# Regrouping the Vector work of the first two FFN up-projection pairs: operand-generator steps and the low part of the third weight sum

A Trainium2 kernel in Tile, reviewed for correctness before it was run.

## The reference

~~~python
import jax, jax.numpy as jnp
from jax import lax
import numpy as np
D_MODEL = 1024
BATCH = 1
SEQ = 128
DEPTH = 1
DEC_BATCH = 1
DEC_SEQ = 512
PAST_LEN = 128
GRID_W = 64
EPS = 1e-6
CONV_W = 3
N_BRANCH = 4
D_A = 256
H_B = 4
DK_B = 64
DV_B = 64
DQK_B = H_B * DK_B
D_B = H_B * DV_B
HGRN_CHUNK = 32
H_C = 4
HD_C = 64
D_C = H_C * HD_C
NA_ROWS = 8
NA_COLS = 16
NA_QCB = NA_COLS
NA_KCB = 2 * NA_COLS
G_D = 4
D_D = 256
CHUNK_D = 128
D_FF = 2816
IN_SIZES = (D_A, D_A, D_A, DQK_B, DQK_B, DQK_B, D_B, D_B, D_C, D_C, D_C, D_D, D_D)
W_IN = sum(IN_SIZES)
IN_SPLITS = tuple(int(s) for s in np.cumsum(IN_SIZES)[:-1])
kernel_name = 'hybrid_gated_mixers_diffusion_step'
def rmsnorm(x, g):
    xf = x.astype(jnp.float32)
    y = xf * lax.rsqrt(jnp.mean(xf * xf, axis=-1, keepdims=True) + EPS)
    return (y * g.astype(jnp.float32)).astype(x.dtype)
def dwconv3(x, w, b):
    xp = jnp.pad(x, ((0, 0), (1, 1), (0, 0)))
    return xp[:, :-2] * w[0] + xp[:, 1:-1] * w[1] + xp[:, 2:] * w[2] + b
def _heads(t, n_heads):
    b, s, _ = t.shape
    return t.reshape(b, s, n_heads, -1).transpose(0, 2, 1, 3)
def _merge_heads(t):
    b, h, s, d = t.shape
    return t.transpose(0, 2, 1, 3).reshape(b, s, h * d)
def hgrn2_chunk_scan(q, k, log_f, v, s0):
    b_, h_, t_, _ = q.shape
    dv = v.shape[-1]
    nc = t_ // HGRN_CHUNK
    def chunks(a):
        return a.astype(jnp.float32).reshape(b_, h_, nc, HGRN_CHUNK, a.shape[-1])
    q, k, log_f, v = chunks(q), chunks(k), chunks(log_f), chunks(v)
    cum = jnp.cumsum(log_f, axis=3)
    tri = jnp.tril(jnp.ones((HGRN_CHUNK, HGRN_CHUNK), dtype=bool))[:, :, None]
    rel = cum[:, :, :, :, None, :] - cum[:, :, :, None, :, :]
    decay = jnp.exp(jnp.where(tri, rel, -jnp.inf))
    scores = jnp.einsum('bhctd,bhcsd,bhctsd->bhcts', q, k, decay)
    o_intra = jnp.einsum('bhcts,bhcsv->bhctv', scores, v)
    cum_end = cum[:, :, :, -1, :]
    u = jnp.einsum('bhcsd,bhcsv->bhcdv', k * jnp.exp(cum_end[:, :, :, None, :] - cum), v)
    g = jnp.exp(cum_end)
    def step(s, gu):
        g_c, u_c = gu
        return g_c[..., None] * s + u_c, s
    s_last, s_in = lax.scan(step, s0.astype(jnp.float32), (jnp.moveaxis(g, 2, 0), jnp.moveaxis(u, 2, 0)))
    s_in = jnp.moveaxis(s_in, 0, 2)
    o_inter = jnp.einsum('bhctd,bhcdv->bhctv', q * jnp.exp(cum), s_in)
    return (o_intra + o_inter).reshape(b_, h_, t_, dv), s_last
def hgrn2_bidir(q, z_f, z_b, i, g, lb_f, lb_b, norm_g, s0_f, s0_b):
    qh = _heads(jax.nn.silu(q), H_B)
    ih = _heads(i, H_B)
    def gates(z, lb):
        zf = z.astype(jnp.float32)
        lb = lb.astype(jnp.float32)
        log_f = jnp.log(lb + (1.0 - lb) * jax.nn.sigmoid(zf))
        k = (1.0 - lb) * jax.nn.sigmoid(-zf)
        return _heads(log_f, H_B), _heads(k, H_B)
    logf_f, k_f = gates(z_f, lb_f)
    logf_b, k_b = gates(z_b, lb_b)
    o_f, s_f = hgrn2_chunk_scan(qh, k_f, logf_f, ih, s0_f)
    def flip(t):
        return jnp.flip(t, axis=2)
    o_b, s_b = hgrn2_chunk_scan(flip(qh), flip(k_b), flip(logf_b), flip(ih), s0_b)
    o = o_f + flip(o_b)
    o = o * lax.rsqrt(jnp.mean(o * o, axis=-1, keepdims=True) + EPS)
    o = _merge_heads(o) * norm_g.astype(jnp.float32)
    return (o * jax.nn.silu(g.astype(jnp.float32))).astype(g.dtype), s_f, s_b
def context_attention(q, k, v):
    s = jnp.einsum('bhqd,bhkd->bhqk', q, k).astype(jnp.float32)
    p = jax.nn.softmax(s, axis=-1).astype(v.dtype)
    return jnp.einsum('bhqk,bhkd->bhqd', p, v)
def neighbourhood_attention(q, k, v, k_ctx, v_ctx, rpb):
    bsz, nh, t_len, hd = q.shape
    rows = t_len // GRID_W
    kr = min(NA_ROWS, rows)
    ncb = GRID_W // NA_QCB
    r_idx = jnp.arange(rows)
    key_rows = jnp.clip(r_idx - kr // 2, 0, rows - kr)[:, None] + jnp.arange(kr)[None, :]
    q_cols = jnp.arange(ncb)[:, None] * NA_QCB + jnp.arange(NA_QCB)[None, :]
    win_start = jnp.clip(q_cols - NA_COLS // 2, 0, GRID_W - NA_COLS)
    key_cols = (jnp.clip(jnp.arange(ncb) * NA_QCB - NA_COLS // 2, 0, GRID_W - NA_KCB)[:, None]
                + jnp.arange(NA_KCB)[None, :])
    kc = key_cols[:, None, :]
    valid = (kc >= win_start[:, :, None]) & (kc < win_start[:, :, None] + NA_COLS)
    d_row = key_rows - r_idx[:, None] + (NA_ROWS - 1)
    d_col = jnp.clip(kc - q_cols[:, :, None] + (NA_COLS - 1), 0, 2 * NA_COLS - 2)
    bias = rpb[:, d_row[:, None, None, :, None], d_col[None, :, :, None, :]].astype(jnp.float32)
    def gather(t):
        tg = t.reshape(bsz, nh, rows, GRID_W, hd)
        return jnp.take(jnp.take(tg, key_rows, axis=2), key_cols, axis=4)
    k_win, v_win = gather(k), gather(v)
    qg = q.reshape(bsz, nh, rows, ncb, NA_QCB, hd)
    s_win = jnp.einsum('bhrnqd,bhrjnkd->bhrnqjk', qg, k_win).astype(jnp.float32) + bias[None]
    s_win = jnp.where(valid[:, :, None, :], s_win, -jnp.inf)
    n_win = kr * NA_KCB
    s_ctx = jnp.einsum('bhrnqd,bhpd->bhrnqp', qg, k_ctx).astype(jnp.float32)
    s_all = jnp.concatenate([s_win.reshape(bsz, nh, rows, ncb, NA_QCB, n_win), s_ctx], axis=-1)
    p = jax.nn.softmax(s_all, axis=-1)
    p_win = p[..., :n_win].reshape(s_win.shape).astype(v.dtype)
    p_ctx = p[..., n_win:].astype(v.dtype)
    out = (jnp.einsum('bhrnqjk,bhrjnkd->bhrnqd', p_win, v_win)
           + jnp.einsum('bhrnqp,bhpd->bhrnqd', p_ctx, v_ctx))
    return out.reshape(bsz, nh, t_len, hd)
def chunk_gmlp(u, v, norm_g, ws, b):
    bsz, t_len, _ = v.shape
    nch = t_len // CHUNK_D
    vg = rmsnorm(v, norm_g).reshape(bsz, nch, CHUNK_D, G_D, D_D // G_D)
    mixed = jnp.einsum('gts,bnsgc->bntgc', ws, vg) + b.T[None, None, :, :, None]
    return u * mixed.reshape(bsz, t_len, D_D)
def conv_ffn(h, w_up, cw, cb, w_down):
    z = dwconv3(h @ w_up, cw, cb)
    a, g = jnp.split(z, 2, axis=-1)
    return (jax.nn.silu(g) * a) @ w_down
def token_mixers(h, lw, lb_f, lb_b, ctx_k=None, ctx_v=None, s0_f=None, s0_b=None):
    bsz = h.shape[0]
    proj = h @ lw['w_in']
    (a_x, a_b, a_c, b_q, b_ff, b_fb, b_i, b_g, c_q, c_k, c_v, d_u, d_v) = jnp.split(proj, IN_SPLITS, axis=-1)
    y_a = a_b * dwconv3(a_c * a_x, lw['conv_a_w'], lw['conv_a_b'])
    if s0_f is None:
        s0_f = jnp.zeros((bsz, H_B, DK_B, DV_B), jnp.float32)
        s0_b = jnp.zeros((bsz, H_B, DK_B, DV_B), jnp.float32)
    y_b, s_f, s_b = hgrn2_bidir(b_q, b_ff, b_fb, b_i, b_g, lb_f, lb_b, lw['hgrn_norm_g'], s0_f, s0_b)
    qh = _heads(c_q, H_C) * (HD_C ** -0.5)
    kh = _heads(c_k, H_C)
    vh = _heads(c_v, H_C)
    if ctx_k is None:
        y_c = _merge_heads(context_attention(qh, kh, vh))
    else:
        y_c = _merge_heads(neighbourhood_attention(qh, kh, vh, ctx_k, ctx_v, lw['na_rpb']))
    y_d = chunk_gmlp(d_u, d_v, lw['gmlp_norm_g'], lw['gmlp_ws'], lw['gmlp_b'])
    g_a, g_b, g_c, g_d = jnp.split(jax.nn.sigmoid(h @ lw['w_gate'] + lw['b_gate']), N_BRANCH, axis=-1)
    merged = (g_a * (y_a @ lw['w_br_a']) + g_b * (y_b @ lw['w_br_b'])
              + g_c * (y_c @ lw['w_br_c']) + g_d * (y_d @ lw['w_br_d']))
    return merged @ lw['w_o'], kh, vh, s_f, s_b
def trunk_layer(x, cvec, lw, lb_f, lb_b, ctx_k=None, ctx_v=None, s0_f=None, s0_b=None):
    mod = jax.nn.silu(cvec) @ lw['w_ada'] + lw['b_ada']
    if mod.ndim == 2:
        mod = mod[:, None, :]
    sh1, sc1, g1, sh2, sc2, g2 = jnp.split(mod, 6, axis=-1)
    h = rmsnorm(x, lw['norm1_g']) * (1.0 + sc1) + sh1
    mix, kh, vh, s_f, s_b = token_mixers(h, lw, lb_f, lb_b, ctx_k, ctx_v, s0_f, s0_b)
    x = x + g1 * mix
    h = rmsnorm(x, lw['norm2_g']) * (1.0 + sc2) + sh2
    x = x + g2 * conv_ffn(h, lw['w_up'], lw['ffn_conv_w'], lw['ffn_conv_b'], lw['w_down'])
    return x, kh, vh, s_f, s_b
def setup_inputs(seed: int = 0) -> dict:
    key = jax.random.key(seed)
    ks = jax.random.split(key, 32)
    f32 = jnp.float32
    D = D_MODEL
    def nrm(i, shape, scale):
        return jax.random.normal(ks[i], shape, f32) * scale
    return {
        'x_prompt': nrm(0, (BATCH, SEQ, D), 1.0),
        'x_sample': nrm(1, (DEC_BATCH, DEC_SEQ, D), 1.0),
        'cache_k': nrm(2, (DEC_BATCH, DEPTH, H_C, PAST_LEN, HD_C), 1.0),
        'cache_v': nrm(3, (DEC_BATCH, DEPTH, H_C, PAST_LEN, HD_C), 1.0),
        'state_hgrn': nrm(4, (DEC_BATCH, DEPTH, 2, H_B, DK_B, DV_B), 0.5),
        'c': nrm(5, (DEC_BATCH, D), 1.0),
        'c_ctx': nrm(6, (D,), 1.0),
        'norm1_g': 1.0 + nrm(7, (DEPTH, D), 0.05),
        'norm2_g': 1.0 + nrm(8, (DEPTH, D), 0.05),
        'w_ada': nrm(9, (DEPTH, D, 6 * D), 0.5 * D ** -0.5),
        'b_ada': nrm(10, (DEPTH, 6 * D), 0.01),
        'w_in': nrm(11, (DEPTH, D, W_IN), D ** -0.5),
        'conv_a_w': nrm(12, (DEPTH, CONV_W, D_A), CONV_W ** -0.5),
        'conv_a_b': nrm(13, (DEPTH, D_A), 0.01),
        'hgrn_lb': nrm(14, (DEPTH, 2, DQK_B), 0.5),
        'hgrn_norm_g': 1.0 + nrm(15, (DEPTH, D_B), 0.05),
        'na_rpb': nrm(16, (DEPTH, H_C, 2 * NA_ROWS - 1, 2 * NA_COLS - 1), 0.1),
        'gmlp_norm_g': 1.0 + nrm(17, (DEPTH, D_D), 0.05),
        'gmlp_ws': nrm(18, (DEPTH, G_D, CHUNK_D, CHUNK_D), CHUNK_D ** -0.5),
        'gmlp_b': 1.0 + nrm(19, (DEPTH, G_D, CHUNK_D), 0.05),
        'w_br_a': nrm(20, (DEPTH, D_A, D), D_A ** -0.5),
        'w_br_b': nrm(21, (DEPTH, D_B, D), D_B ** -0.5),
        'w_br_c': nrm(22, (DEPTH, D_C, D), D_C ** -0.5),
        'w_br_d': nrm(23, (DEPTH, D_D, D), D_D ** -0.5),
        'w_gate': nrm(24, (DEPTH, D, N_BRANCH * D), D ** -0.5),
        'b_gate': nrm(25, (DEPTH, N_BRANCH * D), 0.01),
        'w_o': nrm(26, (DEPTH, D, D), D ** -0.5),
        'w_up': nrm(27, (DEPTH, D, 2 * D_FF), D ** -0.5),
        'ffn_conv_w': nrm(28, (DEPTH, CONV_W, 2 * D_FF), CONV_W ** -0.5),
        'ffn_conv_b': nrm(29, (DEPTH, 2 * D_FF), 0.01),
        'w_down': nrm(30, (DEPTH, D_FF, D), D_FF ** -0.5),
        'final_norm_g': 1.0 + nrm(31, (D,), 0.05),
    }
def reference(x_prompt, x_sample, cache_k, cache_v, state_hgrn, c, c_ctx, norm1_g, norm2_g, w_ada, b_ada,
              w_in, conv_a_w, conv_a_b, hgrn_lb, hgrn_norm_g, na_rpb, gmlp_norm_g, gmlp_ws, gmlp_b,
              w_br_a, w_br_b, w_br_c, w_br_d, w_gate, b_gate, w_o, w_up, ffn_conv_w, ffn_conv_b, w_down,
              final_norm_g):
    lb = jnp.cumsum(jax.nn.softmax(hgrn_lb.astype(jnp.float32), axis=0), axis=0)
    lb = lb - lb[:1]
    xp, xs = x_prompt, x_sample
    ks, vs, ss = [], [], []
    for l in range(DEPTH):
        lw = {
            'norm1_g': norm1_g[l], 'norm2_g': norm2_g[l], 'w_ada': w_ada[l], 'b_ada': b_ada[l],
            'w_in': w_in[l], 'conv_a_w': conv_a_w[l], 'conv_a_b': conv_a_b[l],
            'hgrn_norm_g': hgrn_norm_g[l], 'na_rpb': na_rpb[l], 'gmlp_norm_g': gmlp_norm_g[l],
            'gmlp_ws': gmlp_ws[l], 'gmlp_b': gmlp_b[l], 'w_br_a': w_br_a[l], 'w_br_b': w_br_b[l],
            'w_br_c': w_br_c[l], 'w_br_d': w_br_d[l], 'w_gate': w_gate[l], 'b_gate': b_gate[l],
            'w_o': w_o[l], 'w_up': w_up[l], 'ffn_conv_w': ffn_conv_w[l], 'ffn_conv_b': ffn_conv_b[l],
            'w_down': w_down[l],
        }
        xp, kh, vh, s_f, s_b = trunk_layer(xp, c_ctx, lw, lb[l, 0], lb[l, 1])
        ks.append(kh)
        vs.append(vh)
        ss.append(jnp.stack([s_f, s_b], axis=1))
        xs, _, _, _, _ = trunk_layer(xs, c, lw, lb[l, 0], lb[l, 1], cache_k[:, l], cache_v[:, l],
                                     state_hgrn[:, l, 0], state_hgrn[:, l, 1])
    y_prompt = rmsnorm(xp, final_norm_g)
    y_sample = rmsnorm(xs, final_norm_g)
    new_cache_k = jnp.stack(ks, axis=1)
    new_cache_v = jnp.stack(vs, axis=1)
    new_state_hgrn = jnp.stack(ss, axis=1).astype(x_prompt.dtype)
    return (y_prompt, y_sample, new_cache_k, new_cache_v, new_state_hgrn)
_drawn_inputs = setup_inputs
def setup_inputs(seed=0):
    import zlib
    import numpy as np
    out = dict(_drawn_inputs(seed))
    spreads = {}
    factors = {'cache_k': 5.01,
     'cache_v': 4.28,
     'state_hgrn': 8.0,
     'norm2_g': 3.999,
     'b_ada': 3.288,
     'conv_a_b': 47.643,
     'hgrn_norm_g': 8.0,
     'na_rpb': 64.0,
     'gmlp_norm_g': 6.602,
     'gmlp_b': 6.509,
     'b_gate': 8.0,
     'ffn_conv_b': 8.0}
    for name, (base, spread) in spreads.items():
        noise = np.random.default_rng([zlib.crc32(name.encode()), seed]).standard_normal(out[name].shape)
        drawn = base * np.exp(spread * noise) if base else spread * noise
        out[name] = __import__('jax').numpy.asarray(drawn.astype(out[name].dtype))
    for name, factor in factors.items():
        out[name] = (out[name] * factor).astype(out[name].dtype)
    return out
~~~

## The kernel before

This version passed the check below.

Parts that the change does not touch are left out, as marked.

~~~python
from contextlib import ExitStack
import numpy as np
import concourse.bass as bass
import concourse.tile as tile
from concourse import mybir
from concourse._compat import with_exitstack
F32 = mybir.dt.float32
F32R = mybir.dt.float32r
U8 = mybir.dt.uint8
AF = mybir.ActivationFunctionType
ALU = mybir.AluOpType
AX = mybir.AxisListType
P = 128
HD = [4, 5, 2.1, 7, 2.2, 1.4, 1.5, 5, 2.0, 2, 11]
NPAIR = 22
BRIDGE = 4
WARM = [80, 120]
LOADS = "p x0 x1 c x2 x3 x4 a0 W0a W1a W2a a1 a2 W0b a3 W1b W2b a4 a5 a6 a7"
FIRST = """
silu ba lb0 sq0 pw0 sq1 sc0 pw1 sq2 T00 sc1 T01 ev00 pw2 ev01 T10 sq3 T11 sc2 sq4 ev11 T20 pw3 T21
sc3 ev10 pw4 ev20 ev21 T30 lb1 A0 sc4 ev30 wh0a T40 ad0 T31 wl0a ev40 AT0 T41 ev31 wh1a rd0 wh2a
ev41 m10 m00 wl1a xa0 A1 wl2a xb0 ha0 P00 ad1 hb0 P01 lo0 AT1 A2 rd1 lb2 wh0b Q00 m11 P02 ad2 m01
# ... lines 23 to 28 left out
UE = [3, 2.4, 6]
GO = 2.5
T = 640
TS = 512
HC = 320
D = 1024
EPS = 1e-6
DFF = 2816
NFF = DFF // P
OFF = dict(ax=0, ab=256, ac=512, q=768, ff=1024, fb=1280, i=1536, g=1792,
           cq=2048, ck=2304, cv=2560, du=2816, dv=3072)
SECTIONS = ["ff", "fb", "q", "i", "g", "dv", "du", "ck", "cq", "cv", "ac", "ax", "ab"]
C_C, C_BADA, C_N1, C_N2 = 0, 16, 64, 72
C_CAW, C_CAB, C_LB, C_HN, C_GN, C_BG = 80, 86, 88, 92, 94, 96
PREV = [(0, 320, 1), (320, 511, 321), (512, 639, 513)]
NEXT = [(1, 320, 0), (320, 512, 319), (513, 640, 512)]
@with_exitstack
def tile_step(ctx: ExitStack, tc: tile.TileContext, a: dict, outs: list, dbg=None):
    nc = tc.nc
    *o_y, o_ck, o_cv, o_st = outs
    PSUM = bass.MemoryType.PSUM
    const = ctx.enter_context(tc.tile_pool(name="const", bufs=1))
    big = ctx.enter_context(tc.tile_pool(name="big", bufs=1))
    wp = ctx.enter_context(tc.tile_pool(name="wp", bufs=3))
    rp = ctx.enter_context(tc.tile_pool(name="rp", bufs=3))
    gp = ctx.enter_context(tc.tile_pool(name="gp", bufs=4))
    dram = ctx.enter_context(tc.tile_pool(name="dram", bufs=1, space=bass.MemoryType.DRAM))
    sp = ctx.enter_context(tc.tile_pool(name="sp", bufs=2))
    psg = ctx.enter_context(tc.tile_pool(name="psg", bufs=2, space=PSUM))
    psm = ctx.enter_context(tc.tile_pool(name="psm", bufs=4, space=PSUM))
# ... lines 59 to 63 left out
    def step(j):
        try:
            j[0] = now[0] + (next(j[1]) or 0.0) * j[2]
        except StopIteration:
            jobs.remove(j)
# ... lines 69 to 91 left out
    def region(tag, shape, dt=F32):
        return big.tile(shape, dt, tag=tag, name=nm(tag))
    def pm():
        return psm.tile([P, 512], F32, tag="m", name=nm("m"))
    def pg():
        return psg.tile([P, 2, 512], F32, tag="g", name=nm("g"))
# ... lines 98 to 112 left out
    cst = const.tile([P, 160], F32, name="cst")
    ident, id32 = cst[:, 0:P], cst[:, P:160]
    p1 = const.tile([P, P], F32, name="p1t")
    ones = const.tile([P, 32], F32, name="ones")
    onesf = const.tile([P, P], F32, name="onesf")
    vec.memset(ones, 1.0)
    vec.memset(onesf, 1.0)
    heads = const.tile([P, 2], F32, name="heads")
# ... lines 121 to 123 left out
    neghalf = const.tile([P, 20], F32, name="neghalf")
    vec.memset(neghalf, -0.5)
    warm = const.tile([P, 64], mybir.dt.bfloat16, name="warm")
# ... lines 127 to 139 left out
    scv = const.tile([P, 8, 32], F32, name="scv")
    pool.memset(scv, 0.0)
    bada1 = const.tile([P, 48], F32, name="bada1")
    dss = const.tile([P, 8], F32, name="dss")
    modt = const.tile([P, 48, 2], F32, name="modt")
# ... lines 145 to 150 left out
    gcol = const.tile([P, 3, 2, 8], F32, name="gcol")
    def ada_cols(fs, tag, homes, gap):
# ... lines 153 to 167 left out
        for f in fs:
            load(f + (1 if tag is not None else 2))
            raw = raws.pop(f)
            junk = gp.tile([P, D], mybir.dt.bfloat16, tag="gt", name=nm("junk"))
            ar = sp.tile([P, 2], F32, tag="red", name=nm("ar"))
# ... lines 173 to 203 left out
    def feat(src, kt=8):
        raw = rp.tile([P, kt, P], F32, tag="raw", name=nm("raw"))
        nc.sync.dma_start(raw, src)
        def prep(parts=False, tag=None):
            if tag is None:
                w = wp.tile([P, 2, kt, P], F32R, tag="w", name=nm("w"))
# ... lines 210 to 218 left out
    def rows(src, nk, nc_, tag=None, dma=False):
        raw = rp.tile([P, nk, nc_], F32, tag="raw", name=nm("raw"))
        nc.sync.dma_start(raw, src)
        def prep():
            if tag is None:
                w = wp.tile([P, 2, nk, nc_], F32R, tag="w", name=nm("w"))
            else:
                w = big.tile([P, 2, nk, nc_], F32R, tag=tag, name=nm("w"))
# ... lines 227 to 252 left out
    R = {}
# ... lines 254 to 313 left out
    def hgrn():
# ... lines 315 to 348 left out
        def keys(l):
            B = 1 << l
# ... lines 351 to 356 left out
        tot = sp.tile([P, 2, 2, 5], F32, tag="tot", name=nm("tot"), bufs=1)
        for l in range(7):
            B = 1 << l
# ... lines 360 to 366 left out
            W = 64 if l == 6 else 32
# ... lines 368 to 416 left out
        stt = sp.tile([P, 2, 2, 64], F32, tag="stt", name=nm("stt"), bufs=1)
# ... lines 418 to 459 left out
        ss = sp.tile([P, 20], F32, tag="hss", name=nm("hss"), bufs=1)
# ... lines 461 to 548 left out
    def attn():
# ... lines 550 to 600 left out
        ast = sp.tile([P, 48], F32, tag="ast", name=nm("ast"), bufs=1)
# ... lines 602 to 714 left out
    SLACK = {"q": 1.3, "du": 1.4, "ax": 1.0, "cv": 1.1}
# ... lines 716 to 753 left out
    TOK = ["i", "dv"]
# ... lines 755 to 762 left out
    hdr = dram.tile([2, P, 4, T], F32, name="hdr")
    BR = ["d", "a", "b", "c"]
    GI = dict(a=0, b=1, c=2, d=3)
    PAIRS = [(bi, n) for bi in range(1, 4) for n in range(4)]
    GPAIR = len(PAIRS)
    ycd = dram.tile([P, 2, 2, T], F32, name="ycd")
    merged = []
    MHT = ["C", "A", "B", "D"]
    mh = {}
    def gate_tile(bi, n, w):
# ... lines 773 to 777 left out
        gt = gp.tile([P, T], F32, tag="gt", name=nm("gt"))
# ... lines 779 to 807 left out
    wsum = dram.tile([4, P, 11, 512], F32, name="wsum")
# ... lines 809 to 857 left out
    def gp_load(p_):
        bi, n = gp_id(p_)
        r = [rp.tile([P, 10, P], F32, tag="raw", name=nm("raw"))]
        r.append(region("G", [P, 10, P]) if p_ % 2 == 0 else rp.tile([P, 10, P], F32, tag="raw", name=nm("raw")))
# ... lines 862 to 864 left out
    def gunit(p_, i):
        if p_ % 2 == 0:
            return wp.tile([P, 5, 4, P], F32R, tag="w", name=nm("w"))
# ... lines 868 to 904 left out
    PROD = {1: ("A", 0, 2), 2: ("A", 1, 3), 5: ("B", 0, 2), 6: ("B", 1, 3), 7: ("B", 4, 4),
# ... lines 906 to 939 left out
    def g_pair(p_, r):
        n, q = p_ + 1, p_ - 1
        inner, nx = p_ < GPAIR, n < GPAIR
        if inner:
            b1, b3 = pm()[:, 0:HC], pm()[:, 0:HC]
            ga = gw[p_, "gt", 0] = gp.tile([P, T], F32, tag="gt", name=nm("ga"))
            gb = gw[p_, "gt", 1] = gp.tile([P, T], F32, tag="gt", name=nm("gb"))
# ... lines 947 to 1009 left out
    if GPAIR:
        GATES = len(units)
# ... lines 1012 to 1015 left out
    st2 = const.tile([P, 4, 4], F32, name="st2")
    axs = [None]
    x2d = dram.tile([2, P, 4, T], F32, name="x2d")
    dsh = const.tile([P, 4, 2], F32, name="dsh")
    KO = ((0, 1, 4, 5), (2, 3, 6, 7))
    HOLD = 5
# ... lines 1022 to 1030 left out
    def square(n, c, first, later=None):
# ... lines 1032 to 1035 left out
        q = gp.tile([P, HC], F32, tag="gt", name=nm("q"))
# ... lines 1037 to 1045 left out
        pe(0.5)
    def stats_s(c, m):
        s = st2[:, c, 0:3]
        ovec.tensor_scalar(s, m[:, 0:6].rearrange("p (j v) -> p j v", v=2)[:, :, 0], EPS, None, ALU.add)
        opool.tensor_tensor(s, s, neghalf[:, 0:3], ALU.pow)
        return s
    def stats_d(c):
        dg = gp.tile([P, 3, P], F32, tag="gt", name=nm("dg"))
        ovec.tensor_tensor(dg, ident.unsqueeze(1).to_broadcast([P, 3, P]),
                           st2[:, c, 0:3].unsqueeze(2).to_broadcast([P, 3, P]), ALU.mult)
        return dg
    def stats_b(c, m):
        stats_s(c, m)
        return stats_d(c)
    def stats_c(dg, m):
        for j, (t, w) in enumerate(((0, P), (P, P), (2 * P, HC - 2 * P))):
            mm(m[:, t:t + w], onesf, dg[:, j, P - w:P], start=True, stop=True)
        pe(0.6)
    def half_home(c):
        if c not in hh:
            hh[c] = region(("XL1", "X1")[c], [P, 2, 4, HC])
        return hh[c]
    def scaled(n, c):
        for (t0, t1, v) in pieces(c):
            oact(half_home(c)[:, n // 4, n % 4, t0:t1], x2s(n, c)[:, t0:t1], AF.Copy, scale=modt[:, 32 + n, v:v + 1])
    def normed(c, q, m):
        f = hh[c][:, q]
        ovec.tensor_tensor(f, f, m[:, 0:HC].unsqueeze(1).to_broadcast([P, 4, HC]), ALU.mult)
    def shifted(c, q, ks, on_vec, col=None):
        f = hh[c][:, q]
        for k in ks:
            for (t0, t1, v) in pieces(c):
                x, sh = f[:, k, t0:t1], modt[:, 24 + 4 * q + k, v:v + 1] if col is None else col[:, k, v:v + 1]
                if on_vec:
                    ovec.tensor_scalar(x, x, sh, None, ALU.add)
                else:
                    oact(x, x, AF.Identity, bias=sh)
    def part(hi, lo, v):
        oact(hi, v, AF.Copy)
        ovec.tensor_tensor(lo, v, hi.bitcast(F32), ALU.subtract)
    def wo_mm(o, w, c, ks, first, last):
        for k in ks:
            for i, (hw, hx) in enumerate(((0, 0), (0, 1), (1, 0))):
                mm(o, w[:, hw, k, :], mh[k // 2][:, hx, k % 2, c * HC:(c + 1) * HC],
                   start=(first and k == ks[0] and i == 0), stop=(last and k == ks[-1] and i == 2))
            tick(0.44)
    def wo_end(o, n, c):
        add_out(o, n, c, 0)
        square(n, c, n == 0)
    def wo_full(n, c, w):
        o = pm()[:, 0:HC]
        wo_mm(o, w, c, KO[0] + KO[1], True, True)
        wo_end(o, n, c)
    def wo_tile(n, w):
        if n == 0:
            start(up_early(), UE[2])
            axs[0] = region("G", [P, 2, HC])
            x2t.extend([region("E", [P, 4, T]), region("X0", [P, 4, T])])
            for i in range(2):
                pool.dma_start(x2t[i], a["x_t"][:, 4 * i:4 * i + 4])
        wo[n] = w
        if n < 2:
            g = pg()
            wo["o", n] = [g[:, c, 0:HC] for c in range(2)]
            for c in range(2):
                wo_mm(wo["o", n][c], w, c, KO[0], True, False)
            if n == 1:
                for i in range(2):
                    for c in range(2):
                        wo_mm(wo["o", i][c], wo[i], c, KO[1], False, True)
                        wo_end(wo["o", i][c], i, c)
            return
        for c in range(2 if n < HOLD else 1):
            wo_full(n, c, w)
        if n == HOLD - 1:
            drain(lambda: "early" in R)
            for c in range(2):
                for i in range(HOLD):
                    scaled(i, c)
            nc.sync.dma_start(x2d[0], x2t[0])
        if n >= HOLD:
            scaled(n, 0)
        if n < 7:
            return
        nc.sync.dma_start(x2d[1][:, :, 0:HC], x2t[1][:, :, 0:HC])
        xw = hh["w"] = region("XH", [P, 4, 4, HC], F32R)
        vec.tensor_tensor(dsh, modt[:, 24:28], modt[:, 28:32], ALU.subtract)
        sm, rb = pm(), pm()
        o = pm()[:, 0:HC]
        wo_mm(o, wo[5], 1, KO[0], True, False)
        stats_a(0, sm)
        dg = stats_b(0, sm)
        wo_mm(o, wo[5], 1, KO[1], False, True)
        wo_end(o, 5, 1)
        scaled(5, 1)
        o = pm()[:, 0:HC]
        wo_mm(o, wo[6], 1, KO[0], True, False)
        stats_c(dg, rb)
        for q in range(2):
            normed(0, q, rb)
            shifted(0, q, (0, 1), True)
            shifted(0, q, (2, 3), False)
        for q in range(2):
            part(xw[:, 2 * q], xw[:, 2 * q + 1], hh[0][:, q])
        wo_mm(o, wo[6], 1, KO[1], False, True)
        wo_end(o, 6, 1)
        scaled(6, 1)
        wo_full(7, 1, w)
        scaled(7, 1)
        nc.sync.dma_start(x2d[1][:, :, HC:T], x2t[1][:, :, HC:T])
    for n in range(8):
        plain(lambda n=n: feat(a["w_o"][n]), lambda w, n=n: wo_tile(n, w))
    actd = dram.tile([NPAIR, P, T], F32, name="actd")
    fx = {}
    up = {}
    def up_load(p_):
        r = []
        for h in range(2):
            if h == 1 and p_ % 2 == 1 and p_ > 1:
                r.append(region("G", [P, 2, 4, P]))
            else:
                r.append(rp.tile([P, 2, 4, P], F32, tag="raw", name=nm("raw")))
            nc.sync.dma_start(r[h], a["w_up"][p_, h])
        return r
    def unit(p_, i):
        tag = None if p_ % 2 else ("MG1" if p_ == 0 else "MG0", "E", "C")[i]
        if tag is None:
            return wp.tile([P, 5, 4, P], F32R, tag="w", name=nm("w"))
        return region(tag, [P, 5, 4, P], F32R)
    def up_ah(p_, raw):
        w = up[p_, "A"] = unit(p_, 0)
        oact(w[:, 0:2], raw, AF.Copy)
    def low_dma(w, x):
        oact(w, x, AF.Copy, scale=-1.0)
        opool.dma_start(w, x, accum_op=ALU.add)
    def up_al(p_, raw):
        w = up[p_, "A"]
        ovec.tensor_tensor(w[:, 2:4], raw, w[:, 0:2].bitcast(F32), ALU.subtract)
    def sums(p_):
        if "S" not in fx:
            fx["S"] = region("F", [P, 5, 4, P])
        return fx["S"]
    upd = dram.tile([4, P, 5, 4, P], F32, name="upd")
    def up_early():
        x = region("XH", [P, 5, 8, P])
        ra, r1, r2 = x[:, 0], x[:, 3], x[:, 4]
        r3 = region("XL1", [P, 8, P])
        rb = region("H", [P, 8, P])
        for r, p_, h in ((r2, 2, 0), (r3, 3, 0), (ra, 0, 0), (rb, 0, 1), (r1, 1, 0)):
            nc.sync.dma_start(r, a["w_up"][p_, h].rearrange("p a b c -> p (a b) c"))
        flat = lambda v: v.rearrange("p a b c -> p (a b) c")
        yield UE[0]
        for r, tag, i in ((r2, "XL0", 0), (r3, "F", 1)):
            w = region(tag, [P, 4, 4, P], F32R)
            part(flat(w[:, 0:2]), flat(w[:, 2:4]), r)
            nc.sync.dma_start(upd[i][:, 0:4], w.bitcast(F32))
            yield UE[1]
        for p_, r, tag in ((0, ra, "MG1"), (1, r1, "S0")):
            w = up[p_, "A"] = region(tag, [P, 4, 4, P], F32R)
            part(flat(w[:, 0:2]), flat(w[:, 2:4]), r)
            yield UE[1]
        s = x[:, 1:3].rearrange("p a b c -> p (a b) c")
        b11, b21, b22, b12 = ra[:, 0:4], ra[:, 4:8], rb[:, 0:4], rb[:, 4:8]
        q = [s[:, 4 * i:4 * i + 4] for i in range(4)]
        vec.tensor_tensor(q[0], b11, b12, ALU.add)
        vec.tensor_tensor(q[1], q[0], b22, ALU.add)
        vec.tensor_tensor(q[2], b12, b22, ALU.add)
        yield UE[1]
        vec.tensor_tensor(q[3], q[1], b21, ALU.add)
        b, c = [region(t, [P, 5, 4, P], F32R) for t in ("XL1", "XL0")]
        part(flat(b[:, 0:2]), flat(b[:, 2:4]), s[:, 0:8])
        part(b[:, 4], c[:, 4], q[2])
        nc.sync.dma_start(upd[2], b.bitcast(F32))
        yield UE[1]
        for i, v in enumerate((q[3], b22)):
            part(c[:, i], c[:, 2 + i], v)
        nc.sync.dma_start(upd[3], c.bitcast(F32))
        R["early"] = True
    def up_back(p_, u, w, i, n):
        up[p_, u] = w
        pool.dma_start(w[:, 0:n], upd[i][:, 0:n])
    def up_sums(p_, r, part):
        s = sums(p_)
        (b11, b21), (b22, b12) = [[x[:, i] for i in range(2)] for x in r]
        if part == 0:
            ovec.tensor_tensor(s[:, 0], b11, b12, ALU.add)
            ovec.tensor_tensor(s[:, 1], s[:, 0], b22, ALU.add)
            ovec.tensor_tensor(s[:, 2], b12, b22, ALU.add)
        else:
            ovec.tensor_tensor(s[:, 3 + p_ % 2], s[:, 1], b21, ALU.add)
    def up_b(p_):
        s = sums(p_)
        b = up[p_, "B"] = unit(p_, 1)
        c = up[p_, "C"] = unit(p_, 2)
        oact(b[:, 0:2], s[:, 0:2], AF.Copy)
        oact(b[:, 4], s[:, 2], AF.Copy)
        return b, c
    def up_bl(p_):
        s, b, c = sums(p_), up[p_, "B"], up[p_, "C"]
        ovec.tensor_tensor(b[:, 2:4], s[:, 0:2], b[:, 0:2].bitcast(F32), ALU.subtract)
        if p_ == 1:
            next(fx["op"])
        ovec.tensor_tensor(c[:, 4], s[:, 2], b[:, 4].bitcast(F32), ALU.subtract)
    def up_c(p_, r):
        c = up[p_, "C"]
        for i, x in enumerate((sums(p_)[:, 3 + p_ % 2], r[1][:, 0])):
            oact(c[:, i], x, AF.Copy)
            low_dma(c[:, 2 + i].rearrange("p b c -> p (b c)"), x.rearrange("p b c -> p (b c)"))
    def prod(o, p_, i, first, part=None):
        u, ih, il = PROD[i]
        wh = up[p_, u][:, ih]
        wl = up[p_, "C" if i == 7 else u][:, il]
        xh_, xl_ = fx["x"][i]
        for k in range(4) if part is not None else ():
            for j, (w, x) in enumerate(((wl, xh_),) if part else ((wh, xh_), (wh, xl_))):
                mm(o, w[:, k, :], x[:, k, :], start=(first and not part and k == 0 and j == 0),
                   stop=(part == 1 and k == 3), skip_group_check=True)
                tick(0.147)
        if p_ < 2:
            for j, (w, x) in enumerate(((wh, xh_),) + (((wl, xh_), (wh, xl_)), ((wh, xl_), (wl, xh_)))[p_]):
                for k in range(4):
                    mm(o, w[:, k, :], x[:, k, :], start=(first and k == 0 and j == 0),
                       stop=(k == 3 and j == 2), skip_group_check=True)
                    tick(0.147)
            return
        for k in range(4) if part is None else ():
            for j, (w, x) in enumerate(((wh, xh_), (wh, xl_), (wl, xh_))):
                mm(o, w[:, k, :], x[:, k, :], start=(first and k == 0 and j == 0),
                   stop=(k == 3 and j == 2), skip_group_check=True)
            tick(0.44)
    def up_start(p_):
        if p_ == 2 or p_ == 3:
            up[p_, "b"] = [pm()[:, 0:HC], None]
        else:
            g = pg()
            up[p_, "b"] = [g[:, 0, 0:HC], g[:, 1, 0:HC]]
        if p_ >= BRIDGE:
            prod(up[p_, "b"][0], p_, 1, True)
            first_copy(p_)
        b3 = up[p_, "b3"] = pm()[:, 0:HC]
        if p_ >= BRIDGE:
            prod(b3, p_, 2, True)
        else:
            for part in range(2):
                prod(up[p_, "b"][0], p_, 1, True, part)
                prod(b3, p_, 2, True, part)
        if p_ < BRIDGE - 1:
            first_copy(p_)
            if p_ < 2:
                first_sum(p_)
    def first_copy(p_):
        s1 = up[p_, "s1"] = gp.tile([P, HC], F32, tag="gt", name=nm("s1"))
        oact(s1, up[p_, "b"][0], AF.Copy)
    def first_sum(p_):
        ovec.tensor_tensor(ubuf(p_, 0)[:, 1:1 + HC], up[p_, "b3"], up[p_, "s1"], ALU.add)
    UW = 642
    def ubuf(p_, i):
        key = ("MG1", "X0")[i] + "u"
        if key not in fx:
            fx[key] = region(key[:-1], [P, 2560])
            for j in range(4):
                z = fx[key][:, UW * j:UW * j + 1]
                opool.memset(z, 0.0)
                if j < 3:
                    opool.memset(fx[key][:, UW * j + TS + 1:UW * j + TS + 2], 0.0)
        o = UW * (p_ % 3)
        return fx[key][:, o:o + UW + 1]
    def tmp(i):
        if i == 2:
            return xz()[:, 3 * 641:3 * 641 + HC]
        ubuf(0, i)
        return fx[("MG1u", "X0u")[i]][:, 3 * UW + 1:3 * UW + 1 + HC]
    def xz():
        if "z" not in fx:
            fx["z"] = region("X1", [P, 2560])
        return fx["z"]
    zc = [0]
    def centre(p_, i):
        n = p_ + 22 * i
        z = up[p_, "z", i] = xz()[:, 641 * (zc[0] % 3):641 * (zc[0] % 3) + 641]
        zc[0] += 1
        oact(z, ubuf(p_, i)[:, 1:642], AF.Identity, scale=p2[:, 44 + n:45 + n], bias=p2[:, 132 + n:133 + n])
    def taps(p_, i):
        n = p_ + 22 * i
        u, z = ubuf(p_, i), up[p_, "z", i]
        ovec.scalar_tensor_tensor(z, u[:, 0:641], p2[:, n:n + 1], z, ALU.mult, ALU.add)
        ovec.scalar_tensor_tensor(z, u[:, 2:643], p2[:, 88 + n:89 + n], z, ALU.mult, ALU.add)
    def gate(p_):
        oact(up[p_, "z", 1], up[p_, "z", 1], AF.Silu)
    def gated(p_):
        za, zg = up[p_, "z", 0], up[p_, "z", 1]
        ovec.tensor_tensor(zg, zg, za, ALU.mult)
    def keep(p_):
        opool.dma_start(actd[p_][:, 0:TS], up[p_, "z", 1][:, 0:TS])
        opool.dma_start(actd[p_][:, TS:T], up[p_, "z", 1][:, TS + 1:T + 1])
    S2 = ((0, 192, 321), (192, HC, 514))
    def up_u2(p_):
        if up[p_, "b"][1] is None:
            up[p_, "b"][1] = pm()[:, 0:HC]
        b1 = up[p_, "b"][0]
        prod(b1, p_, 6, False)
        oact(tmp(p_ % 2), b1, AF.Copy)
    def up_pair(p_, r):
        n, q, o = p_ + 1, p_ - 1, p_ - 2
        inner, nx = p_ < NPAIR, n < NPAIR
        if p_ == 0:
            prod(up[p_, "b"][1], p_, 5, True)
            up_u2(p_)
            first_sum(2)
        if o >= 0:
            taps(o, 1)
        if q >= 0:
            u = tmp(2) if q else gp.tile([P, HC], F32, tag="gt", name=nm("u"))
            oact(u, up[q, "b"][0], AF.Copy)
            for (i0, i1, c) in S2:
                ovec.tensor_tensor(ubuf(q, 1)[:, c:c + i1 - i0], up[q, "b"][1][:, i0:i1], u[:, i0:i1],
                                  ALU.subtract)
            if q == 0:
                next(fx["op"])
        if nx and n >= BRIDGE:
            up_ah(n, r[n][0])
            up_al(n, r[n][0])
        if inner and p_ >= BRIDGE:
            up_start(p_)
            first_sum(p_)
        if o >= 0:
            gate(o)
            gated(o)
        if nx and p_:
            up_sums(n, r[n], 0)
            up_sums(n, r[n], 1)
        if inner and p_:
            up_c(p_, r[p_])
        if o >= 0:
            keep(o)
        if inner:
            if p_ + 2 < NPAIR:
                r[p_ + 2] = up_load(p_ + 2)
            elif p_ + 2 == NPAIR:
                down_start(0)
        else:
            prep([1], [1])
        if q >= 0:
            c1 = up[q, "b"][0]
            prod(c1, q, 4, False)
            for (i0, i1, c) in S2:
                oact(ubuf(q, 0)[:, c:c + i1 - i0], c1[:, i0:i1], AF.Copy)
            centre(q, 0)
            taps(q, 0)
            if p_ == 1:
                first_copy(3)
                first_sum(3)
        if inner and p_:
            up_u2(p_)
        if q >= 0:
            prod(up[q, "b"][1], q, 3, False)
            ovec.tensor_tensor(ubuf(q, 1)[:, 1:1 + HC], up[q, "b"][1], tmp(q % 2), ALU.subtract)
        if nx:
            up_b(n)
        if not inner:
            prep([2], [])
        if q >= 0:
            centre(q, 1)
        if not inner:
            prep([], [2])
        if nx:
            up_bl(n)
        if inner:
            b1, b2 = up[p_, "b"]
            if p_:
                prod(b2, p_, 5, True)
            prod(b1, p_, 7, False)
        if p_ == NPAIR - 1:
            down_start(1)
    def operand(n, x, tag):
        r = region(tag, [P, 2, 4, HC], F32R)
        fx["x"][n] = r[:, 0], r[:, 1]
        oact(r[:, 0], x, AF.Copy)
        return lambda: ovec.tensor_tensor(r[:, 1], x, r[:, 0].bitcast(F32), ALU.subtract)
    def diff(ks):
        a, b = hh[1][:, 0, ks[0]:ks[-1] + 1], hh[1][:, 1, ks[0]:ks[-1] + 1]
        ovec.tensor_tensor(a, a, b, ALU.subtract)
    def operands(m):
        (a11, a12), (t5, a22) = [[hh[c][:, q] for q in range(2)] for c in range(2)]
        t = region("X0", [P, 2, 4, HC])
        t6, t7 = t[:, 0], t[:, 1]
        normed(1, 0, m)
        shifted(1, 0, (0, 1), True, dsh)
        shifted(1, 0, (2, 3), False, dsh)
        normed(1, 1, m)
        l5 = operand(5, t5, "B")
        yield
        shifted(1, 1, (2, 3), False)
        ovec.tensor_tensor(t6, t5, a11, ALU.subtract)
        l6 = operand(6, t6, "A")
        l5()
        shifted(1, 1, (0, 1), False)
        l6()
        l4 = operand(4, a22, "XL0")
        yield
        ovec.scalar_tensor_tensor(t7, t6, -1.0, a22, ALU.mult, ALU.subtract)
        l7 = operand(7, t7, "D")
        l4()
        l7()
        yield
        ovec.tensor_tensor(t5, a12, t6, ALU.add)
        yield
        l3 = operand(3, t5, "XL1")
        l3()
        yield
    def up_all(_):
        xw = hh["w"]
        fx["x"] = {1: (xw[:, 0], xw[:, 1]), 2: (xw[:, 2], xw[:, 3])}
        up_back(2, "A", unit(2, 0), 0, 4)
        up_back(3, "A", unit(3, 0), 1, 4)
        r = {1: up_load(1)}
        up_sums(1, r[1], 0)
        up_sums(1, r[1], 1)
        fixed[0] = True
        g = [pg(), pg()]
        for p_ in range(2):
            up[p_, "b"] = [g[p_][:, c, 0:HC] for c in range(2)]
        dg = None
        for p_ in range(BRIDGE):
            if p_ > 1:
                up[p_, "b"] = [pm()[:, 0:HC], None]
            b3 = up[p_, "b3"] = pm()[:, 0:HC]
            prod(up[p_, "b"][0], p_, 1, True)
            if p_ < BRIDGE - 1:
                first_copy(p_)
            if p_ == 0:
                stats_a(1, g[0][:, 1])
                diff(range(3))
                stats_s(1, g[0][:, 1])
                diff((3,))
                dg = stats_d(1)
            if p_ == 1:
                stats_c(dg, g[1][:, 1])
                fx["op"] = operands(g[1][:, 1])
                next(fx["op"])
                up_back(0, "B", unit(0, 1), 2, 5)
                up_back(0, "C", unit(0, 2), 3, 5)
            prod(b3, p_, 2, True)
            if p_ < 2:
                first_sum(p_)
            if p_ == 1:
                next(fx["op"])
        next(fx["op"])
        for p_ in range(NPAIR + 1):
            up_pair(p_, r)
        taps(NPAIR - 1, 1)
        gate(NPAIR - 1)
        gated(NPAIR - 1)
        keep(NPAIR - 1)
        fixed[0] = False
    units.append((lambda: None, lambda pr: None, up_all))
    dn, slots = {}, {}
    RG = ["E", "C", "MG0", "A", "B", "D"]
    ORDER = (1, 5, 6, 3, 7, 2, 4)
    BLOCK = {1: (0, 0), 2: (1, 0), 3: (1, 1)}
    WSUM = {5: 0, 6: 1, 4: 2, 7: 3}
    STARTS = (1, 5, 2)
    GR = [(p_, g) for p_ in ORDER for g in range(6)]
    FIRST_BANKS = (1, 6, 7, 4)
    X_DMA = [(p_, g) for p_ in (6, 3, 7) for g in (3, 5)]
    def many(g):
        return 1 if g == 5 else 2
    def atile(o, k, n):
        i = 12 * o + k
        tag = RG[i // 8]
        if tag not in dn:
            dn[tag] = region(tag, [P, 8, HC])
        return dn[tag][:, i % 8:i % 8 + n]
    def back(o, h, c, k0, k1, eng):
        dst = atile(o, k0, k1 - k0)
        src = actd[11 * h + k0:11 * h + k1].rearrange("n p t -> p n t")
        eng.dma_start(dst, src[:, :, c * HC:(c + 1) * HC])
    def backs(o, h, c, eng=nc.sync):
        k = 0
        while k < 11:
            k1 = min(11, k + 8 - (12 * o + k) % 8)
            back(o, h, c, k, k1, eng)
            k = k1
    def chain(g):
        tag, n, at = (("S0", 4, 2 * g), ("S0", 4, 2 * g), ("H", 2, 0), ("F", 5, 0), ("F", 5, 2), ("F", 5, 4))[g]
        if "w" + tag not in dn:
            dn["w" + tag] = region(tag, [P, n, 512])
        return dn["w" + tag][:, at:at + many(g)]
    def wblock(p_, g):
        w = a["w_down"][BLOCK[p_][0], BLOCK[p_][1]] if p_ in BLOCK else wsum[WSUM[p_]]
        return w[:, 2 * g:2 * g + many(g)]
    flat2 = lambda x: x.rearrange("p a b -> p (a b)")
    def load_group(i):
        p_, g = GR[i]
        nc.sync.dma_start(chain(g), wblock(p_, g))
    def ring(i):
        tag, j = (("XH", i % 8), ("XL%d" % (i % 8 // 2 - 2), i % 2))[i % 8 > 3]
        if "r" + tag not in dn:
            dn["r" + tag] = region(tag, [P, 4 if tag == "XH" else 2, 2, 2, HC], F32R)
        return dn["r" + tag][:, j]
    def w_hi(i):
        p_, g = GR[i]
        w = slots["w", i] = wp.tile([P, 2, 2, 512], F32R, tag="w", name=nm("w"))
        oact(w[:, 0, 0:many(g)], chain(g), AF.Copy)
    def w_lo(i):
        p_, g = GR[i]
        n, w = many(g), slots["w", i]
        ovec.tensor_tensor(w[:, 1, 0:n], chain(g), w[:, 0, 0:n].bitcast(F32), ALU.subtract)
        if i + 6 < len(GR):
            load_group(i + 6)
    def x_sum(i):
        p_, g = GR[i]
        n, k = many(g), 2 * g
        a11, a21, a22, a12 = [atile(o, k, n) for o in range(4)] if p_ != 1 else [atile(0, k, n)] * 4
        x = {1: a11, 5: a22, 6: a22, 7: a21, 2: a12, 4: a11}.get(p_)
        if x is None:
            x = gp.tile([P, 2, HC], F32, tag="gt", name=nm("x"))[:, 0:n]
        if p_ in (5, 6, 3, 7):
            y, z = {5: (a21, a22), 6: (a22, a11), 3: (a12, a22), 7: (a11, a21)}[p_]
# ... lines 1565 to 1600 left out
    ENDS = {1: (0, 0, 1), 5: (4, 1, 1), 6: (4, 0, 2), 3: (4, 0, 1), 7: (4, 1, 2), 2: (0, 0, 1), 4: (0, 1, 1)}
# ... lines 1602 to 1619 left out
    TP = ((0, P), (P, P), (2 * P, HC - 2 * P))
# ... lines 1621 to 1625 left out
    def down_all(_):
# ... lines 1627 to 1634 left out
        for i, (p_, g) in enumerate(GR):
# ... lines 1636 to 1663 left out
            if p_ == 4 and g == 3:
                stats_c(stats_d(0), g2[1])
                tail.append(down_end_f(g2[1]))
                for _ in range(4):
                    next(tail[0])
        for j in range(4):
            if j == 3:
# ... lines 1671 to 1674 left out
            if j < 2:
                for _ in range(2):
                    next(tail[0])
            add_out(o[j], j, 1, 1)
            add_up()
            q = gp.tile([P, HC], F32, tag="gt", name=nm("q"))
# ... lines 1681 to 1688 left out
        for k, x in enumerate((axs[0][:, 1], q)):
            if k:
                last = gp.tile([P, HC], F32, tag="gt", name=nm("last"))
# ... lines 1692 to 1709 left out
    DMA_AHEAD, PREP_AHEAD = 4, 2
    UP = len(units) - 2
# ... lines 1712 to 1722 left out
    st1 = const.tile([P, 16], F32, name="st1")
    lbt = const.tile([P, 5, 4], F32, name="lbt")
# ... lines 1725 to 1730 left out
    def load(x):
# ... lines 1732 to 1739 left out
        else:
            if x[2] == "a":
                fs["raw", i] = rp.tile([P, 8, P], F32, tag="raw", name=nm("raw"))
                fs["w", i] = wp.tile([P, 2, 8, P], F32R, tag="w", name=nm("w"))
            p_ = "ab".index(x[2])
            osp.dma_start(half(i, p_)[0], a["w_in"][OFF[SECTIONS[i // 2]] // P + i % 2][:, 4 * p_:4 * p_ + 4])
    def norm_op(x, i):
        m = st1[:, i:i + 1]
        if x == "sq":
            junk = gp.tile([P, D], mybir.dt.bfloat16, tag="gt", name=nm("junk"))
# ... lines 1750 to 1775 left out
    def ada_op(x, k):
# ... lines 1777 to 1784 left out
        if x == "ad":
            ad = fs["ad", k] = gp.tile([P, 256], F32, tag="gt", name=nm("ad"))
# ... lines 1787 to 1790 left out
        elif x == "rd":
            red = fs["red", k] = sp.tile([P, 2, 2], F32, tag="red", name=nm("red"))
# ... lines 1793 to 1860 left out
    p2 = const.tile([P, 184], F32, name="p2t")
    nc.sync.dma_start(p2, a["p2"])
    lmask = const.tile([P, 5, 32], U8, name="lmask")
    lmr = region("G", [P, 5, 32])
    nc.sync.dma_start(lmr, a["lmask"])
    st_in = const.tile([P, 2, 2, 64], F32, name="st_in")
# ... lines 1867 to 1883 left out
_OUTS = [((128, 8, 320), "float32"), ((320, 1024), "float32"), ((1, 1, 4, 128, 64), "float32"),
         ((1, 1, 4, 128, 64), "float32"), ((1, 1, 2, 4, 64, 64), "float32")]
def host_arrays(inputs):
# ... lines 1887 to 1940 left out
    for l in range(5):
        B = 1 << l
# ... lines 1943 to 1946 left out
def build(arrays, dbg_shapes=None):
    import concourse.bacc as _bacc
    nc = _bacc.Bacc("TRN2", target_bir_lowering=False, num_devices=1, dynamic_dma_scratch_size=4096)
    args = {k: nc.dram_tensor(f"in_{k}_dram", v.shape, mybir.dt.from_np(v.dtype), kind="ExternalInput").ap()
            for k, v in arrays.items()}
    outs = [nc.dram_tensor(f"out_{i}_dram", s, mybir.dt.from_np(np.dtype(d)), kind="ExternalOutput").ap()
            for i, (s, d) in enumerate(_OUTS)]
    dbg = None
    if dbg_shapes:
        dbg = {k: nc.dram_tensor(f"dbg_{k}", s, F32, kind="ExternalOutput").ap() for k, s in dbg_shapes.items()}
# ... lines 1957 to 1968 left out
~~~

## The change

The change takes Vector work out of up-projection pair 0, where it sat inside `up_bl(1)`, and places it at the start of pair 1. The low part of the third weight sum becomes its own function, `up_bm`. For pair 1 it runs between the last two steps of the activation-operand generator; for later pairs it still follows directly in `up_bl`. The arithmetic is meant to stay the same, with a shorter Vector queue ahead of the first products.

~~~diff
--- before.py
+++ after.py
@@ -1242,10 +1242,12 @@
         return b, c
     def up_bl(p_):
         s, b, c = sums(p_), up[p_, "B"], up[p_, "C"]
         ovec.tensor_tensor(b[:, 2:4], s[:, 0:2], b[:, 0:2].bitcast(F32), ALU.subtract)
-        if p_ == 1:
-            next(fx["op"])
+        if p_ > 1:
+            up_bm(p_)
+    def up_bm(p_):
+        s, b, c = sums(p_), up[p_, "B"], up[p_, "C"]
         ovec.tensor_tensor(c[:, 4], s[:, 2], b[:, 4].bitcast(F32), ALU.subtract)
     def up_c(p_, r):
         c = up[p_, "C"]
         for i, x in enumerate((sums(p_)[:, 3 + p_ % 2], r[1][:, 0])):
@@ -1360,8 +1362,10 @@
             for (i0, i1, c) in S2:
                 ovec.tensor_tensor(ubuf(q, 1)[:, c:c + i1 - i0], up[q, "b"][1][:, i0:i1], u[:, i0:i1],
                                   ALU.subtract)
             if q == 0:
+                next(fx["op"])
+                up_bm(1)
                 next(fx["op"])
         if nx and n >= BRIDGE:
             up_ah(n, r[n][0])
             up_al(n, r[n][0])
~~~

## The check

The check is the build for the chip, then a run in the instruction-level simulator with its race detector on. The run must end, and the outputs must be finite and agree with the reference within bounds. The ways it can end:

A. it passes
B. a data race: two accesses to the same memory (SBUF, PSUM or DRAM) that nothing orders, a PSUM bank conflict among them
C. a semaphore race: a wait that different increments can meet, or an increment or clear that is not ordered with a wait and can change what the wait sees
D. deadlock or hang: instructions wait on each other for ever, whether the build finds the cycle, the simulator stops, or the run times out
E. NaN or inf turns up in an output or on the way
F. wrong values: finite, but they differ from the reference by more than the check allows
G. a read of memory that was never written or still holds another tile's data, or an access out of bounds
H. the build refuses the kernel: no space, an operand or instruction that the hardware rules do not allow, or a check of the builder such as low-precision accumulation
I. the chip stops the program with an error

## The review, before the run

**Generator count.** `operands` has five yields. Before the change, `up_all` consumes three, `up_bl(1)` in `up_pair(0)` the fourth, and the `q == 0` branch of `up_pair(1)` the fifth. Now the fourth and fifth are both consumed in `up_pair(1)`. The total is still five, so there is no StopIteration and no step is lost.

**`up_bm(1)`.** It writes `c[:, 4]`, which is read only by product 7 (`up[p_, "C" if i == 7 else u][:, il]`) at the end of `up_pair(1)`. The write comes earlier. It reads `s[:, 2]`, and the next write there is `up_sums(2, …, 0)`, later in the same pair. It also reads `b[:, 4]`, written in pair 0 by `up_b(1)`. Safe.

**wp slots (3).** `up[3,"A"]`, `up[1,"B"]` and `up[1,"C"]` fill them. The first write of `up[1,"C"]` moves to pair 1, still after B's and before `up_c(1)`. Safe.

**X1 and XL1.** Step five reads `t5` in X1 (`hh[1][:, 0]`) and writes the new XL1 tile through `operand(3, t5, "XL1")`. Step four reads `a12` from the old XL1 just before. `xz()` first takes X1 in `centre(0, 0)`, after step five. The order is right. Product 3 of pair 0 uses `fx["x"][3]` later in `up_pair(1)`. Safe.

**X0, the doubtful place.** `operands` makes `t = region("X0", [P, 2, 4, HC])` with `t6, t7 = t[:, 0], t[:, 1]`. The fourth step is `ovec.tensor_tensor(t5, a12, t6, ALU.add)`, the last reader of that tile. The pool `big` has `bufs=1`, so X0 has one slot.

The next X0 tile is `ubuf(·, 1)`, made by `region(key[:-1], [P, 2560])`. Its first call was traced as follows:
- `first_sum` uses `ubuf(p_, 0)`, which is MG1.
- `up_u2(0)` uses `tmp(0)`, also MG1.
- `taps(o, 1)` needs `o >= 0`, so pair 2 or later.
- The first call is therefore in `up_pair(1)`: `ovec.tensor_tensor(ubuf(q, 1)[:, c:c + i1 - i0], …, ALU.subtract)`. The border memsets on `opool` come with it.

Before the change, step four ran in pair 0, ahead of this. Now both `next(fx["op"])` calls stand after the S2 loop. The code writes the new X0 tile first and reads `t6` from the old one afterwards.

Tile frees the slot only when every accessor of the old tile is done, and the add is one of them. The waits are:
- The `opool` memsets and the two S2 subtracts wait for the old X0 to be released.
- The release waits for the add `t5 = a12 + t6`.
- The add follows the two subtracts on Vector.

If Vector order is held to code order, this is a closed cycle over one slot, and the scheduler finds it at build.

Whether order is held depends on the hidden definition of `ovec`. `up_all` sets `fixed[0] = True` around this whole phase. Compute goes through `ovec`, `oact` and `opool`, and the original set one generator step between two halves of `up_bl`. That placement suggests that code order is issue order. If the scheduler were free, it could hoist the ready add above the subtracts and the kernel would pass. Nothing else in the add depends on the new tile.

**Race or stale read.** Release follows all accessors, so the new tile should not be placed over a live `t6`. A silent overwrite is unlikely.

**PSUM, numerics, shapes.** Bank use, product order per accumulation, dtypes and shapes are unchanged. `up_bm` for p > 1 emits the same instruction in the same place.

**Least trust:** the first `next(fx["op"])` after the S2 loop, which reads `t6` after `ubuf(0, 1)` has claimed X0.

Chances: A 13%, B 2%, C 1%, D 74%, E 1%, F 2%, G 4%, H 3%, I 0%.

Forecast: D.

## The result

The version deadlocked.

~~~text
DeadlockException: Deadlock detected!
Tile F_786_9471 (needed by I-9472, InstDMACopy from kernel.py::1544) is waiting for a slot of tag 'F' of pool 'big' (bufs=1); all of that tag's slots are held by F_600_6632.
Tile raw_628_6880 (needed by I-6881, InstDMACopy from kernel.py::1168) is waiting for a slot of tag 'raw' of pool 'rp' (bufs=3); all of that tag's slots are held by raw_599_6630, raw_621_6832, raw_622_6834.
Tile G_641_7084 (needed by I-7085, InstDMACopy from kernel.py::1168) is waiting for a slot of tag 'G' of pool 'big' (bufs=1); all of that tag's slots are held by G_629_6882.
Tile X0_626_6855 (needed by I-6856, InstMemset from kernel.py::105) is waiting for a slot of tag 'X0' of pool 'big' (bufs=1); all of that tag's slots are held by X0_609_6702.
If the tiles on a line above must be live at the same time, raise bufs= for their tag or give some of them another tag.
  line 1967, in kernel: nc = build(arrays)
  line 1961, in build: with tile.TileContext(nc) as tc:
~~~

## The repair

A later version passed the same check. Against the failing version:

~~~diff
--- before.py
+++ after.py
@@ -1425,20 +1425,19 @@
         r = region(tag, [P, 2, 4, HC], F32R)
         fx["x"][n] = r[:, 0], r[:, 1]
         oact(r[:, 0], x, AF.Copy)
         return lambda: ovec.tensor_tensor(r[:, 1], x, r[:, 0].bitcast(F32), ALU.subtract)
     def diff(ks):
         a, b = hh[1][:, 0, ks[0]:ks[-1] + 1], hh[1][:, 1, ks[0]:ks[-1] + 1]
         ovec.tensor_tensor(a, a, b, ALU.subtract)
     def operands(m):
         (a11, a12), (t5, a22) = [[hh[c][:, q] for q in range(2)] for c in range(2)]
-        t = region("X0", [P, 2, 4, HC])
-        t6, t7 = t[:, 0], t[:, 1]
+        t6, t7 = a11, t5
         normed(1, 0, m)
         shifted(1, 0, (0, 1), True, dsh)
         shifted(1, 0, (2, 3), False, dsh)
         normed(1, 1, m)
         l5 = operand(5, t5, "B")
         yield
         shifted(1, 1, (2, 3), False)
         ovec.tensor_tensor(t6, t5, a11, ALU.subtract)
         l6 = operand(6, t6, "A")
~~~

## Why

**The fault.** Tag `X0` of pool `big` has one slot (`bufs=1`), and the change makes the code ask for a second `X0` tile before the last use of the first.

**The two tiles, in code order.**
- The holder is `X0_609`. It is `t = region("X0", [P, 2, 4, HC])` in `operands`, made at the first `next(fx["op"])` in trip `p_ == 1` of the loop in `up_all`.
- The waiter is `X0_626`, needed by an `InstMemset`. It is the tile of the first `ubuf(q, 1)` call, in `up_pair(1)` with `q == 0`. Its first writes are the border `opool.memset` lines.

The tile numbers agree with a count of the printed `nm` calls. After `F_600` come:
- two `pg()` tiles (601, 602);
- trip 0's `b3`, `s1`, `dg` and the `MG1` buffer (603 to 606);
- trip 1's `b3` and `s1` (607, 608), then `t` (609).

From `raw_621` and `raw_622`, which are `up_load(2)` in pair 0, the two `unit` tiles of `up_b(1)` are 623 and 624. Pair 1's `u` is 625, and `ubuf` is 626.

**The cycle.**
1. The memsets and the two S2 subtracts into `ubuf(q, 1)` need `X0_626`.
2. That slot is free only when every access to `X0_609` is done. The last one is generator step four, `ovec.tensor_tensor(t5, a12, t6, ALU.add)`.
3. The change moved step four from `up_bl(1)` in pair 0 to a point after the S2 loop in pair 1. On Vector it now stands behind the two subtracts.
4. The subtracts cannot run, so the add never runs and the slot is never released.

Before the change step four stood in pair 0, ahead of any `ubuf(·, 1)` call. Step five does not touch `t`, so it could stand after the loop.

**The other lines of the message fit as consequences.**
- `raw_628` is `up_load(3)` in pair 1. It waits on `raw_599` (from `up_load(1)`) and on 621 and 622. Their last readers are `up_c(1)`, `up_sums(2)` and `up_c(2)`, which all stand after the stalled subtracts in code order.
- `G_641` waits behind `G_629`, which is `up_load(3)`'s second half.
- `F_786` waits behind the sums tile `F_600`, which pair after pair still uses.

**The repair.** The line `t6, t7 = a11, t5` replaces the `X0` tile. `t6` now overwrites `a11` in the old `XL1` tile, and `t7` overwrites `t5` in the `X1` tile. `operands` no longer holds `X0`. For its slot, the first `ubuf(·, 1)` now waits for the earlier `x2t[1]`, whose shown uses lie in the output-projection phase.

This cures the fault, because the edge from the slot to step four is gone. The sharing holds in code order:
- `t6 = t5 - a11` is in place, and the printed code uses `a11` only as `t6` afterwards.
- `l5()` reads `t5` before `t7` is written over it, and `l7()` reads `t7` before `t5 = a12 + t6`.
- The next `XL1` tile, in `operand(3, …)`, comes after that add. The next `X1` tile, in `xz()`, comes later still.

The repair keeps the moved `next` calls and `up_bm`. The `up_bm` split plays no part in the cycle.

**Not settled.** The definition of `ovec` and what `fixed[0] = True` does are left out. The deadlock fits Vector work held to code order; no run isolates that.

## On a chip

No harm on a chip follows from this version: the build raised `DeadlockException` inside the `TileContext`, so there was no finished program to load. This rests on the tool message. By the code, placing the new `X0` tile without the wait would overwrite part of `t6` before the add reads it, if Vector keeps code order.

## The review in hindsight

The review was right in letter and cause. The deciding step was tracing the first call that creates `ubuf(·, 1)` past `first_sum`, `up_u2` and `taps` to the S2 loop of `up_pair(1)`. It then set that against the add, the last reader of the old `X0` tile, which now follows the loop. Counting all five yields first made it clear which step had crossed the allocation.

It left open whether `ovec` keeps code order, and that definition is not printed. It inferred the order from `fixed[0] = True` and from the odd place of the old `next` call, and the result agrees. The message's `F`, `raw` and `G` lines were not forecast; they fit as consequences of the same stall. No step of the review is contradicted by the run.

## What to carry to other kernels

When work is moved later, find the last access to every single-slot tile that it touches, and the next request for that tag in code order. If the request now comes first and the delayed access sits behind its writers on the same engine, the build can deadlock; it does where that engine's order is held to code order. Trace buffers that are created on first use to the call that really creates them. For a generator, check each step's last reads separately, since two adjacent steps can differ in what they hold. In a message that lists several tags, the wait that starts the chain need not be the first line.
